# A change to a kernel

A Trainium2 kernel in raw Bass. Each change is traced through the code before it is run; then its result is given, and at the end why.

## The inputs

From the reference program:

~~~python
D_MODEL = 1024
BATCH = 1
SEQ = 512
DEPTH = 1
HEAD_DIM = 64
NORM_EPS = 1e-6
RWKV_HEADS = 8
RWKV_WIDTH = RWKV_HEADS * HEAD_DIM
LORA_DECAY = 64
LORA_AAA = 64
LORA_GATE = 128
RWKV_COLS = 3 * RWKV_WIDTH + LORA_DECAY + LORA_AAA + LORA_GATE
RWKV_SPLITS = (RWKV_WIDTH, 2 * RWKV_WIDTH, 3 * RWKV_WIDTH,
               3 * RWKV_WIDTH + LORA_DECAY, 3 * RWKV_WIDTH + LORA_DECAY + LORA_AAA)
RWKV_GN_EPS = 64e-5
CONV_WIDTH = 512
CONV_K = 3
CONV_COLS = 3 * CONV_WIDTH
ATTN_GROUPS = ((128, 1), (512, 4), (2048, 16))
HEADS_PER_GROUP = 4
ATTN_HEADS = HEADS_PER_GROUP * len(ATTN_GROUPS)
ATTN_WIDTH = ATTN_HEADS * HEAD_DIM
ATTN_COLS = 3 * ATTN_WIDTH
ATTN_OUT_WIDTH = HEADS_PER_GROUP * HEAD_DIM
ALIBI_MAX_EXP = 8.0
N_BRANCH = 3
GATE_COLS = N_BRANCH * D_MODEL
IN_COLS = RWKV_COLS + CONV_COLS + ATTN_COLS + GATE_COLS
IN_SPLITS = (RWKV_COLS, RWKV_COLS + CONV_COLS, RWKV_COLS + CONV_COLS + ATTN_COLS)
D_FF = ((8 * D_MODEL + 767) // 768) * 256
~~~

The reference program's inputs, by name, type and shape:

~~~text
x: float32 [1, 512, 1024]
norm_mix_pre: float32 [1, 1024]
norm_mix_post: float32 [1, 1024]
norm_ffn_pre: float32 [1, 1024]
norm_ffn_post: float32 [1, 1024]
w_in: float32 [1, 1024, 8704]
rwkv_mu: float32 [1, 1792]
rwkv_w0: float32 [1, 512]
rwkv_w_up: float32 [1, 64, 512]
rwkv_a0: float32 [1, 512]
rwkv_a_up: float32 [1, 64, 512]
rwkv_g_up: float32 [1, 128, 512]
rwkv_k_k: float32 [1, 512]
rwkv_k_a: float32 [1, 512]
rwkv_r_k: float32 [1, 8, 64]
rwkv_ln_w: float32 [1, 512]
rwkv_ln_b: float32 [1, 512]
conv_w: float32 [1, 3, 512]
w_branch: float32 [1, 1280, 1024]
w_out: float32 [1, 1024, 1024]
w_ffn_in: float32 [1, 1024, 5632]
w_ffn_out: float32 [1, 2816, 1024]
~~~

## The kernel

This version passes the check below. Parts that the changes do not touch are left out, as marked.

~~~python
import math
from contextlib import ExitStack
import concourse.bass as bass
from concourse import mybir
def hybrid_layer(nc, x, norm_mix_post, norm_ffn_pre, norm_ffn_post, w_in, rwkv_w_up, rwkv_a_up, rwkv_g_up,
                 rwkv_ln_w, rwkv_ln_b, w_branch, w_out, w_ffn_in, w_ffn_out, x_t, channel_params, out, spill):
    F = mybir.dt.float32
    R = mybir.dt.float32r
    I32 = mybir.dt.int32
    ALU = mybir.AluOpType
    ACT = mybir.ActivationFunctionType
    AX = mybir.AxisListType.X
    P = 128
    SEQ, D = x.shape[1], x.shape[2]
    NT = SEQ // P
    KT = D // P
    HD = 64
    RW = rwkv_ln_w.shape[1]
    NH = RW // HD
    NJ = RW // P
    CW = 512
    CJ = CW // P
    HG, NG, NK = 4, 3, 2
# ... lines 24 to 27 left out
    FT = w_ffn_out.shape[1] // P
# ... lines 29 to 32 left out
    CONV_T = 0
# ... lines 34 to 40 left out
    PITCH = SEQ + PAD
    LEVELS = 6
    SC = 256
    SLOT = KT * SC
    N_RWKV = RT * P // SC
    N_WIN = w_in.shape[2] // SC
    PER_T = 6
    LO_PARTS = 4
    S_REST = N_RWKV + NT * PER_T
    N_LEFT = N_WIN - S_REST
    N_MERGE, N_OUT, N_FIN, N_FOUT = D // SC, KT // 2, FT, FT // 2
    S_ATT = N_WIN + 1
# ... lines 53 to 59 stand in the diff
    C_A0 = C_W0 + NJ
    C_KK = C_A0 + NJ
    C_KA = C_KK + NJ
    C_RK = C_KA + NJ
    C_CONV = C_RK + NJ
    C_PRE = C_CONV + 3 * CJ
# ... lines 66 to 69 left out
    PIECES = [(0, 1), (1, 2), (2, 3), (3, 4), (4, 6), (6, KT)]
# ... lines 71 to 73 left out
    with ExitStack() as ctx:
        top = [(nc.sbuf_base + 127) // 128 * 128]
        def size(shape):
            return (4 * math.prod(shape[1:]) + 31) // 32 * 32
        def fixed(name, shape, dt=F):
            t = nc.alloc_sbuf_tensor_at(name, shape, dt, offset=top[0])
            top[0] += size(shape)
            return t
# ... lines 82 to 87 stand in the diff
        causal_chunk = fixed("causal_chunk", [P, 4, HD])
        AT_RUN = top[0]
        chunk_run = fixed("chunk_run", [P, SEQ])
        head_rows = nc.alloc_sbuf_tensor_at("head_rows", [P, 2 * P], F, offset=top[0])
# ... lines 92 to 94 left out
        AT_LORA = top[0]
# ... lines 96 to 102 left out
        def arena(name, shape, offset, dt=F):
            assert ARENA + offset + size(shape) <= nc.sbuf_usable_end, (name, offset)
            return nc.alloc_sbuf_tensor_at(name, shape, dt, offset=ARENA + offset), offset + size(shape)
# ... lines 106 to 110 left out
        AT_Q = up32(ATT_T * PITCH * 4)
        y_c, AT_TAIL = arena("y_c", [P, 2, SEQ], AT_YC)
        causal, _ = arena("causal", [P, 2, P], AT_Q)
        wide_mask, _ = arena("wide_mask", [P, LEVELS, HD], AT_Q + 4 * 2 * P)
# ... lines 115 to 124 left out
        bias_win, _ = arena("bias_win", [P, HG, 2 * P], AT_YC)
# ... lines 126 to 134 left out
        skip_f, _ = arena("skip_f", [P, P], AT_ROWS + 4 * 2 * NJ * P)
        weights, _ = arena("weights", [P, NK, SEQ], AT_TAIL)
# ... lines 137 to 142 left out
        yb_lo, _ = arena("yb_lo", [P, CJ, PITCH], CONV_T * PITCH4, R)
# ... lines 144 to 157 left out
        wt, _ = arena("wt", [P, NH, HD], o)
        cum, o = arena("cum", [P, NJ, P], e)
        tt, _ = arena("tt", [P, NH, HD], e)
# ... lines 161 to 163 left out
        qb, _ = arena("qb", [P, NH, HD // 2], o)
        sq, o = arena("sq", [P, NJ, P], e)
        xs, _ = arena("xs", [P, NH, HD], e)
# ... lines 167 to 177 left out
        y_a, _ = arena("y_a", [P, NJ, SEQ], (o + 512 + 511) // 512 * 512)
# ... lines 179 to 186 left out
        assert o <= (AT_TAIL + 4 * (5 * NH * HD + NJ * P + 2 * RW) + 512 + 511) // 512 * 512
        x_in, o = arena("x_in", [P, NT, D], AT_C)
        gain_mix, o = arena("gain_mix", [P, D], o)
        x_gained, o = arena("x_gained", [P, NT, D], o)
# ... lines 191 to 205 stand in the diff
        class Signal:
            def __init__(self, name, per=1):
                self.sem, self.per = ctx.enter_context(nc.semaphore(name)), per
            def at(self, turn=0, k=0):
                return turn * self.per + k + 1
        def sem(name):
            return ctx.enter_context(nc.semaphore(name))
        raw_loaded = [sem("raw_loaded_even"), sem("raw_loaded_odd")]
        hi_ready, lo_ready, slot_used = sem("hi_ready"), sem("lo_ready"), sem("slot_used")
        piece_loaded = [sem(f"piece_loaded_{i}") for i in range(len(PIECES))]
        second_loaded = [sem(f"second_loaded_{i}") for i in range(len(PIECES) - 1)] + [raw_loaded[1]]
# ... lines 217 to 223 left out
        win_loaded, dil_loaded, conv_loaded = sem("win_loaded"), sem("dil_loaded"), sem("conv_loaded")
# ... lines 225 to 230 left out
        gain_ffn_loaded = sem("gain_ffn_loaded")
# ... lines 232 to 237 left out
        turned, h_hi_ready, h_lo_ready = sem("turned"), sem("h_hi_ready"), sem("h_lo_ready")
# ... lines 239 to 246 left out
        xm_ready, lora_ready, gate_ready = Signal("xm_ready"), Signal("lora_ready"), Signal("gate_ready")
        z_done, g_done = Signal("z_done"), Signal("g_done")
        z_ready, sig_ready, sums_run, exps_ready = Signal("z_ready"), Signal("sig_ready"), Signal("sums_run"), Signal("exps_ready")
        kk_ready, sq_ready, ssq_done, ssq_ready = Signal("kk_ready"), Signal("sq_ready"), Signal("ssq_done"), Signal("ssq_ready")
        norm_ready, ops_ready, g_ready, rk_ready = Signal("norm_ready"), Signal("ops_ready"), Signal("g_ready"), Signal("rk_ready")
        toks_done, toks_ready, bonus_done = Signal("toks_done"), Signal("toks_ready"), Signal("bonus_done")
        mt_done, mt_ready = Signal("mt_done", NH // 2), Signal("mt_ready", NH // 2)
        pairs_ready, halves_ready = Signal("pairs_ready"), Signal("halves_ready")
        excess_done, excess_turned = Signal("excess_done", LEVELS - 1), Signal("excess_turned", LEVELS - 2)
        cross_done, cross_ready = Signal("cross_done"), Signal("cross_ready")
        w_done, w_ready = Signal("w_done"), Signal("w_ready")
        x_done, x_ready = Signal("x_done", 2), Signal("x_ready", 2)
        u_done, u_ready = Signal("u_done", 2), Signal("u_ready", 2)
        s_done, s_ready = Signal("s_done", 2), Signal("s_ready", 2)
        y_done = Signal("y_done", 2)
        y_mid, y_sq, y_var = Signal("y_mid"), Signal("y_sq"), Signal("y_var")
        y_std, y_ready, y_turned, y_a_ready = Signal("y_std"), Signal("y_ready"), Signal("y_turned"), Signal("y_a_ready")
# ... lines 264 to 266 left out
        att_merged, pair_merged, merged_ready = sem("att_merged"), sem("pair_merged"), sem("merged_ready")
        branch_read = sem("branch_read")
        z_tile_done, z_root, x1_ready = sem("z_tile_done"), sem("z_root"), sem("x1_ready")
# ... lines 270 to 275 stand in the diff
            return proj[:, j0:j0 + n, lo:lo + width]
        def head_of(gi, hh, which):
            rows, j = slice(HD * (hh % 2), HD * (hh % 2) + HD), hh // 2
# ... lines 279 to 285 left out
        def lo_of(n, q=LO_PARTS - 1):
            return n * LO_PARTS + (q + 1)
# ... lines 288 to 296 left out
        at = lambda h, c: c if h < NH // 2 else 1 - c
# ... lines 298 to 328 left out
        assert SUMS == QUARTER
        top_of = lambda kind, t=slice(0, NT): small[:, 0:NK * NT * HG].rearrange("p (g t h) -> p g t h", g=NK, t=NT)[:, kind, t]
# ... lines 331 to 336 stand in the diff
        def turn_bank(t, half):
            return (0, 2, 0, 0)[t] + half
        def turned_half(t, half):
            return ps[:, turn_bank(t, half)].rearrange("p (k c) -> p k c", c=P)
        class Chain:
            def __init__(self, eng, s):
                self.eng, self.sem, self.base, self.k, self.per, self.turn = eng, s, 0, 0, 0, 0
            def link(self, ins):
                self.k += 1
                ins.then_inc(self.sem, 1)
                self.eng.wait_ge(self.sem, self.turn * self.per + self.base + self.k)
            def loop(self, per):
                self.base, self.k, self.per = self.base + self.k, 0, per
            def begin(self, turn):
                self.turn, self.k = turn, 0
            def end(self, turns):
                assert self.k == self.per, (self.k, self.per)
                self.base, self.k, self.per, self.turn = self.base + self.per * turns, 0, 0, 0
        @block.sync
        def _(sp):
# ... lines 357 to 361 left out
            def load(n, parts):
                b = par(n)
                if not (isinstance(n, int) and n < 2):
                    sp.wait_ge(lo_ready, lo_of(n - 2))
                for dst, src in parts:
                    sp.dma_start(dst, src).then_inc(raw_loaded[b], 16)
# ... lines 368 to 418 left out
            sp.wait_ge(pv_done, N_PAIRS)
            sp.wait_ge(spilled[1 - last], SPILLED[1 - last])
            sp.wait_ge(spilled[last], SPILLED[last] - 16)
            sp.dma_start(g_att[:, 0:KT // 2], gate[2][:, 0:KT // 2]).then_inc(g_att_loaded[0], 16)
            sp.wait_ge(spilled[last], SPILLED[last])
            sp.dma_start(g_att[:, KT // 2:KT], gate[2][:, KT // 2:KT]).then_inc(g_att_loaded[1], 16)
            load_merge(1)
            sp.wait_ge(y_lo_ready, BT)
            load_gates(0)
            load_gates(1)
            for g in range(2, N_MERGE):
                load_merge(g)
                sp.wait_ge(pair_merged, g - 1)
                load_gates(g)
            for m in range(N_OUT):
                par.b = (S_OUT + m) % 2
                load(S_OUT + m, [(half2(par.b), wo[m])])
                if m == 0:
                    sp.wait_ge(slot_used, S_ATT + 1)
                    sp.dma_start(x_in[:], x[0].rearrange("(t p) d -> p t d", p=P)).then_inc(xin_loaded, 16)
                    sp.dma_start(gain_mix[:], norm_mix_post.broadcast_to((P, D))).then_inc(gains_loaded, 16)
                if m == 1:
# ... lines 441 to 456 stand in the diff
            value = 16 * (n // 2 + n % 2 + extra)
            if i is None:
                return value
            return i * (stride // 2 * (32 if n >= S_FIN else 16)) + value
        @block.gpsimd
        def _(pool):
            g = nc.gpsimd
            ch = Chain(pool, pool_chain)
            link = ch.link
            def low(n, b):
                pool.wait_ge(hi_ready, n + 1)
                for q in range(LO_PARTS):
                    c = slice(q * SLOT // LO_PARTS, (q + 1) * SLOT // LO_PARTS)
                    g.tensor_tensor(w_lo[:, b, c], w_raw[:, b, c], w_hi[:, b, c].bitcast(F), ALU.subtract).then_inc(lo_ready, 1)
            for i, (k0, k1) in enumerate(PIECES):
# ... lines 472 to 476 left out
                g.tensor_tensor(w_lo[:, 0, c], w_raw[:, 0, c], w_hi[:, 0, c].bitcast(F),
                                ALU.subtract).then_inc(piece_lo_ready if k1 < KT else lo_ready, 1 if k1 < KT else LO_PARTS)
# ... lines 479 to 530 left out
            g.iota(step_i[:], [[-1, P]], base=0, channel_multiplier=1).then_inc(dist_ready, 1)
            pool.wait_ge(y_a_ready.sem, NT)
            link(g.memset(head_rows[:], 1.0))
            for kind in range(NK):
                rows = head_rows[QUARTER * kind:QUARTER * (kind + 1)]
                link(g.affine_select(out=rows, in_=rows, compare_op=ALU.is_ge, fill=0.0, base=0,
                                     pattern=[[1, 2 * P]], channel_multiplier=-HD))
                last = g.affine_select(out=rows, in_=rows, compare_op=ALU.is_ge, fill=0.0, base=HD - 1,
                                       pattern=[[-1, 2 * P]], channel_multiplier=HD)
                if kind < NK - 1:
# ... lines 541 to 547 stand in the diff
        def _(act):
            s = nc.scalar
            ch = Chain(act, act_chain)
            link = ch.link
            def high(n, loaded, b):
                act.wait_ge(raw_loaded[b], loaded)
                if not (isinstance(n, int) and n < 2):
                    act.wait_ge(slot_used, n - 1)
                s.copy(w_hi[:, b], w_raw[:, b]).then_inc(hi_ready, 1)
            def root_mean_square(src, junk, c, root, squared, n, done):
                s.activation(junk, src, ACT.Square, accum_out=stat[:, c:c + 1]).then_inc(squared, 1)
                act.wait_ge(squared, n)
                s.activation(stat[:, root:root + 1], stat[:, c:c + 1], ACT.Sqrt, bias=stat[:, S_EPS:S_EPS + 1],
                             scale=1.0 / D).then_inc(done, 1)
            def z_root_of(t, turn, slots):
                if t < NT - 1:
                    act.wait_ge(z_tile_done, turn * (NT - 1) + t + 1)
                else:
                    act.wait_ge(slot_used, slots)
# ... lines 567 to 570 left out
            def high_turned(t):
                for half in range(2):
                    act.wait_ge(turned, 2 * t + half + 1)
                    s.copy(a_hi[:, 4 * half:4 * half + 4, t * P:(t + 1) * P], turned_half(t, half)).then_inc(h_hi_ready, 1)
# ... lines 575 to 784 left out
            for t in range(2 * NJ, BT):
                act.wait_ge(y_c_ready, t - 2 * NJ + 1)
                s.copy(y_hi(t), y_part(t)).then_inc(y_hi_ready, 1)
# ... lines 788 to 792 left out
            for g in range(N_MERGE):
# ... lines 794 to 797 left out
                s.copy(a_hi[:, 2 * g:2 * g + 2], merged[:, 2 * g:2 * g + 2]).then_inc(merged_ready, 1)
# ... lines 799 to 805 left out
            high(S_FIN, raw_value(S_FIN), S_FIN % 2)
            high_turned(1)
            z_root_of(2, 0, S_FIN)
            z_root_of(3, 0, S_FIN)
            high_turned(2)
            high(S_FIN + 1, raw_value(S_FIN + 1), (S_FIN + 1) % 2)
# ... lines 812 to 834 stand in the diff
            for t in range(NT + 1):
                if t < NT:
                    z_root_of(t, 1, N_SLOTS)
                if t > 0:
                    act.wait_ge(row_ready, t)
                    act.dma_start(out[0].rearrange("(t p) d -> t p d", p=P)[t - 1], x1[:, t - 1]).then_inc(out_stored, 16)
        @block.vector
        def _(dve):
            v = nc.vector
            ch = Chain(dve, dve_chain)
            link = ch.link
            def add_normed(t, xin, gain, dst, done):
# ... lines 847 to 850 left out
                v.tensor_tensor(dst[:, t], xin[:, t], row[:], ALU.add).then_inc(done, 1)
# ... lines 852 to 856 left out
            for k in range(KT):
                dve.wait_ge(b_hi_ready, k + 1)
                v.scalar_tensor_tensor(out=b_lo[:, k], in0=x_ct[:, k], scalar=pre[k], in1=b_hi[:, k].bitcast(F),
                                       op0=ALU.mult, op1=ALU.subtract).then_inc(b_lo_ready, 1)
# ... lines 861 to 1265 left out
            def x1_of(t):
                link(v.reciprocal(z_rstd(t), sigma(t)))
                v.scalar_tensor_tensor(out=x1[:, t], in0=x1[:, t], scalar=z_rstd(t), in1=x_in[:, t],
                                       op0=ALU.mult, op1=ALU.add).then_inc(x1_ready, 1)
# ... lines 1270 to 1289 left out
            for t in range(NT):
                dve.wait_ge(x1_root, t + 1)
                link(v.tensor_tensor(x_root(t), x_root(t), sigma(t), ALU.mult))
                link(v.reciprocal(x_root(t), x_root(t)))
# ... lines 1294 to 1325 stand in the diff
            for t in range(NT):
                add_normed(t, x1, gain_ffn, x1, row_ready)
        @block.tensor
        def _(pe):
            t_ = nc.tensor
            def three(dst, w0, w1, a0, a1, first, last):
                t_.matmul(dst, w0, a0, start=first, stop=False)
                t_.matmul(dst, w0, a1, start=False, stop=False)
                return t_.matmul(dst, w1, a0, start=False, stop=last)
            def part_ready(n, q):
                pe.wait_ge(lo_ready, lo_of(n, q))
            def by_channel(n, b, bank, ahi, alo, col_tiles=(0, 1)):
                wh = w_hi[:, b].rearrange("p (k c) -> p k c", k=KT)
                wl = w_lo[:, b].rearrange("p (k c) -> p k c", k=KT)
                for m in col_tiles:
                    c = slice(m * P, (m + 1) * P)
                    for k in range(KT):
                        if m == 0 and k % 2 == 0:
                            part_ready(n, k // 2)
                        last = three(ps[:, bank + m], wh[:, k, c], wl[:, k, c], ahi[:, k], alo[:, k], k == 0, k == KT - 1)
                return last
            def by_token(n, b, ahi, alo, first, final, t, ks=(0, 1), ready=False):
                wh = w_hi[:, b].rearrange("p (k c) -> p k c", k=2)
                wl = w_lo[:, b].rearrange("p (k c) -> p k c", k=2)
                s_ = slice(t * P, (t + 1) * P)
                for k in ks:
                    for half in range(2):
                        if not ready:
                            part_ready(n, 2 * k + half)
                        c = slice(half * SEQ, (half + 1) * SEQ)
                        last = three(ps[:, 2 * t + half], ahi(k)[:, s_], alo(k)[:, s_], wh[:, k, c], wl[:, k, c],
                                     first and k == 0, final and k == 1)
                return last
# ... lines 1359 to 1747 left out
            pe.wait_ge(h_lo_ready, 4)
# ... lines 1749 to 1754 left out
            pe.wait_ge(h_lo_ready, 2 * NT)
            first_ffn(late, 0, range(KT))
            first_ffn(late, 1, range(KT)).then_inc(slot_used, 1)
            n, par = S_FIN + 1, (S_FIN + 1) % 2
            by_channel(n, par, 2 * par, a_hi, a_lo, (0,))
            pe.wait_ge(diag_ready, NT)
            for t in range(NT):
# ... lines 1762 to 1784 stand in the diff
_INS = ["x", "norm_mix_post", "norm_ffn_pre", "norm_ffn_post", "w_in", "rwkv_w_up", "rwkv_a_up", "rwkv_g_up", "rwkv_ln_w", "rwkv_ln_b",
        "w_branch", "w_out", "w_ffn_in", "w_ffn_out", "x_t", "channel_params"]
_PARAMS = ["rwkv_mu", "rwkv_w0", "rwkv_a0", "rwkv_k_k", "rwkv_k_a", "rwkv_r_k", "conv_w", "norm_mix_pre", "norm_ffn_pre"]
def kernel(**inputs):
# ... lines 1789 to 1796 left out
    for name in _INS:
        a = _np.ascontiguousarray(laid[name])
        arrays[name] = a
        args.append(nc.dram_tensor(name, a.shape, mybir.dt.from_np(a.dtype), kind="ExternalInput").ap())
    shape = inputs["x"].shape
    args.append(nc.dram_tensor("out", shape, mybir.dt.float32, kind="ExternalOutput").ap())
    args.append(nc.dram_tensor("spill", ((inputs["w_in"].shape[2] - inputs["rwkv_mu"].shape[1]) // 128, 128, shape[1]), mybir.dt.float32, kind="Internal").ap())
# ... lines 1804 to 1806 left out
~~~

## The check

Each version is built for the chip and then run in the instruction-level simulator with its race detector on. The run must end, and the outputs must be finite and agree with the reference within bounds. A version can fail by a data race, a semaphore race, a deadlock, NaN or inf, wrong values, a read of memory that it has not written, or a refusal by the build. The simulator fills memory that was never written with NaN and refuses most reads of bytes that still belong to an earlier tile.

## Change 1, to the kernel above

~~~diff
--- before.py
+++ after.py
@@ -53,7 +53,9 @@
     S_MERGE = [N_WIN] + [S_ATT + g for g in range(1, N_MERGE)]
     S_OUT = N_WIN + N_MERGE + 1
     S_FIN = S_OUT + N_OUT
-    S_FOUT = S_FIN + N_FIN
+    N_PLAIN = 4
+    N_MIX = N_FIN - N_PLAIN
+    S_FOUT = S_FIN + N_PLAIN
     N_SLOTS = S_FOUT + N_FOUT
     C_MU = 0
     C_W0 = C_MU + RT
@@ -82,6 +84,7 @@
         w_raw = fixed("w_raw", [P, 2, SLOT])
         w_hi = fixed("w_hi", [P, 2, SLOT], R)
         w_lo = fixed("w_lo", [P, 2, SLOT], R)
+        AT_A = top[0]
         a_hi = fixed("a_hi", [P, KT, SEQ], R)
         a_lo = fixed("a_lo", [P, KT, SEQ], R)
         ident = fixed("ident", [P, P])
@@ -191,15 +194,42 @@
         gain_pre, o = arena("gain_pre", [P, D], o)
         gain_both, o = arena("gain_both", [P, D], o)
         f_all, o = arena("f_all", [P, FT, SEQ], 0)
-        f_hi, o = arena("f_hi", [P, 2, 2, SEQ], o, R)
-        f_lo, o = arena("f_lo", [P, 2, 2, SEQ], o, R)
-        x1, o = arena("x1", [P, NT, D], 2 * 4 * FT * SEQ)
-        gain_ffn, o = arena("gain_ffn", [P, D], o)
-        f_sig, e = arena("f_sig", [P, SEQ], o)
-        squares, e = arena("squares", [P, D], o)
-        row, _ = arena("row", [P, D], e)
-        f_gate, e = arena("f_gate", [P, SEQ], e)
-        f_up, e = arena("f_up", [P, SEQ], e)
+        BLK, HALF = KT // 2 * P, SEQ // 2
+        N_FORMS = 7
+        A11, S1, A12, S2, RS, S3, A22 = range(N_FORMS)
+        form_hi, form_lo = [], []
+        for i in range(N_FORMS):
+            t, o = arena(f"form_hi_{i}", [P, KT // 2, HALF], o, R)
+            form_hi.append(t)
+            t, o = arena(f"form_lo_{i}", [P, KT // 2, HALF], o, R)
+            form_lo.append(t)
+        AT_FORM = lambda i: 4 * FT * SEQ + i * 4 * KT * HALF
+        x1, _ = arena("x1", [P, NT, D], o)
+        squares, row_at = arena("squares", [P, D], AT_FORM(S3))
+        row, _ = arena("row", [P, D], row_at)
+        gain_ffn, _ = arena("gain_ffn", [P, D], AT_FORM(A22))
+        f_hi, f_lo = [], []
+        for i in range(2):
+            t, o = arena(f"f_hi_{i}", [P, 2, SEQ], AT_FORM(i), R)
+            f_hi.append(t)
+            t, o = arena(f"f_lo_{i}", [P, 2, SEQ], o, R)
+            f_lo.append(t)
+        a_norm, _ = arena("a_norm", [P, KT, SEQ], 4 * SEQ * 6)
+        s_raw, _ = arena("s_raw", [P, 4, KT // 2, HALF], 4 * SEQ * 14)
+        f_sig, o = arena("f_sig", [P, SEQ], AT_FORM(A22))
+        f_gate, o = arena("f_gate", [P, SEQ], o)
+        f_up, o = arena("f_up", [P, SEQ], o)
+        def turned_over(name, shape, offset, dt=F):
+            assert offset + size(shape) <= 2 * 4 * KT * SEQ
+            return nc.alloc_sbuf_tensor_at(name, shape, dt, offset=AT_A + offset), offset + size(shape)
+        late_hi, o = turned_over("late_hi", [P, 2, 3 * BLK], 0, R)
+        late_lo, o = turned_over("late_lo", [P, 2, 3 * BLK], o, R)
+        t4_raw, o = turned_over("t4_raw", [P, BLK], o)
+        gate_1, o = turned_over("gate_1", [P, HALF], o)
+        gate_2, o = turned_over("gate_2", [P, HALF], o)
+        up_2, o = turned_over("up_2", [P, HALF], o)
+        q5_sb, o = turned_over("q5_sb", [P, 2, HALF], o)
+        t12_raw = nc.alloc_sbuf_tensor_at("t12_raw", [P, 2 * BLK], F, offset=AT_RUN)
         x1_wide, o = arena("x1_wide", [P, NT, D], 0)
         z_gained, o = arena("z_gained", [P, 2, D], o)
         ps = ctx.enter_context(nc.psum_tensor("ps", [P, 8, SEQ], F))
@@ -270,6 +300,51 @@
         f_gate_ready, f_read = sem("f_gate_ready"), sem("f_read")
         silu_sig, f_act_ready, f_hi_ready, f_lo_ready = sem("silu_sig"), sem("f_act_ready"), sem("f_hi_ready"), sem("f_lo_ready")
         row_ready = sem("row_ready")
+        class Later:
+            def __init__(self, earlier, used):
+                self.sem, self.base = earlier, used
+        def after_turns(signal):
+            return Later(signal.sem, NT * signal.per)
+        a_copied = Later(conv_loaded, 16)
+        a_summed = [Later(sem(f"a_summed_{i}"), 0) for i in range(2)]
+        mix_loaded = [Later(second_loaded[i], 16) for i in range(2, 4)]
+        late_lo_landed = [Later(sem(f"late_lo_landed_{i}"), 0) for i in range(2)]
+        lo_groups = [[A11], [S1, A12], [S2, RS, S3], [A22]]
+        lo_group_landed = [sem(f"form_lo_landed_{i}") for i in range(len(lo_groups))]
+        group_of = lambda f: [f in group for group in lo_groups].index(True)
+        a_normed = after_turns(xm_ready)
+        s_made = after_turns(lora_ready)
+        form_hi_ready = after_turns(gate_ready)
+        form_neg_ready = after_turns(z_done)
+        b_hi_made = after_turns(g_done)
+        b_lo_made = after_turns(z_ready)
+        t1_made = after_turns(sig_ready)
+        t2_made = after_turns(sums_run)
+        t3_made = after_turns(exps_ready)
+        t4_made = after_turns(kk_ready)
+        t12_hi_made = after_turns(sq_ready)
+        t12_lo_made = after_turns(ssq_done)
+        t4_hi_made = after_turns(ssq_ready)
+        t4_lo_made = after_turns(norm_ready)
+        late_hi_made = after_turns(ops_ready)
+        late_neg_made = after_turns(g_ready)
+        late_lo_first = after_turns(rk_ready)
+        p1_done = after_turns(toks_done)
+        q5_done = after_turns(toks_ready)
+        c11_done = after_turns(bonus_done)
+        u2_done = after_turns(pairs_ready)
+        c12_done = after_turns(halves_ready)
+        u3_done = after_turns(cross_done)
+        c21_done = after_turns(cross_ready)
+        p1_kept = after_turns(w_done)
+        q5_kept = after_turns(w_ready)
+        y_less = after_turns(y_mid)
+        sig1_ready = after_turns(y_sq)
+        sig2_ready = after_turns(y_var)
+        gate1_made = after_turns(y_std)
+        f1_made = after_turns(y_turned)
+        gate2_made = after_turns(u_done)
+        up2_made = after_turns(s_done)
         SPILLED = [16 * sum(1 for n in range(N_RWKV, N_WIN) if (n - N_RWKV) % 2 == b) for b in range(2)]
         block = ctx.enter_context(nc.Block())
         def cols(j0, n=1, lo=PAD, width=SEQ):
@@ -331,6 +406,19 @@
         sum_of = lambda kind, t=slice(0, NT): small[:, SUMS:SUMS + NK * NT * HG].rearrange("p (g t h) -> p g t h", g=NK, t=NT)[:, kind, t]
         less_top = lambda u: small[:, 2 * SUMS + NT * (u % 4):2 * SUMS + NT * (u % 4) + NT]
         row_scale = g_up
+        EARLY, LATE = slice(0, HALF), slice(HALF, SEQ)
+        K1, K2 = slice(0, KT // 2), slice(KT // 2, KT)
+        a_block = {A11: a_norm[:, K1, EARLY], A12: a_norm[:, K2, EARLY], A22: a_norm[:, K2, LATE]}
+        s_block = {S1: s_raw[:, 0], S2: s_raw[:, 1], S3: s_raw[:, 2], RS: s_raw[:, 3]}
+        form_raw = lambda f: a_block[f] if f in a_block else s_block[f]
+        FORM_ORDER = [A11, S1, A12, S2, RS, S3, A22]
+        mix_buf = lambda s: (S_FOUT + s) % 2
+        x_bank = lambda s: (4, 1, 5)[s % 3]
+        y_mix_bank = lambda s: 6 + s % 2
+        z_mix_bank = lambda s: 2 + s % 2
+        x_ps = lambda s: ps[:, x_bank(s), 0:HALF]
+        y_ps = lambda s: ps[:, y_mix_bank(s), 0:HALF]
+        c11_ps = lambda s: ps[:, z_mix_bank(s), 0:HALF]
         row_diag = lora_up[:].rearrange("p (t c) -> p t c", t=NT)
         row_ones = chunk_run[:, 0:P]
         z_of = lambda t: ps[:, 2 * t:2 * t + 2].rearrange("p a b -> p (a b)")
@@ -441,16 +529,37 @@
                     sp.wait_ge(slot_used, S_OUT)
                     sp.wait_ge(pair_merged, N_MERGE)
                     sp.dma_start(gain_pre[:], norm_ffn_pre.broadcast_to((P, D))).then_inc(gains_loaded, 16)
-            sp.dma_start(gain_ffn[:], norm_ffn_post.broadcast_to((P, D))).then_inc(gain_ffn_loaded, 16)
-            wf2 = w_ffn_in[0].rearrange("(k p) (half n two c) -> n two half p k c", p=P, c=P, half=2, two=2)
-            with sp.Fori(0, N_FIN // 2, 1) as i:
-                for b in range(2):
-                    par.b = (S_FIN + b) % 2
-                    dst = w_raw[:, par.b].rearrange("p (k half c) -> p k half c", k=KT, half=2)
-                    load(i * 2 + (S_FIN + b), [(dst[:, :, 0], wf2[i, b, 0]), (dst[:, :, 1], wf2[i, b, 1])])
+            wf2 = w_ffn_in[0].rearrange("(k p) (half n c) -> n half p k c", p=P, c=P, half=2)
+            for n in range(N_PLAIN):
+                par.b = (S_FIN + n) % 2
+                dst = w_raw[:, par.b].rearrange("p (k half c) -> p k half c", k=KT, half=2)
+                if n == 2:
+                    sp.wait_ge(h_hi_ready, 2 * NT)
+                    sp.dma_start(a_norm[:], a_hi[:].bitcast(F)).then_inc(a_copied.sem, 16)
+                load(S_FIN + n, [(dst[:, :, 0], wf2[n, 0]), (dst[:, :, 1], wf2[n, 1])])
+            def mix_raw_free(s):
+                sp.wait_ge(b_lo_made.sem, b_lo_made.base + s + 1)
+                sp.wait_ge(t4_made.sem, t4_made.base + s + 1)
+                if s == 0:
+                    sp.wait_ge(late_lo_first.sem, late_lo_first.base + 1)
+                else:
+                    sp.wait_ge(late_lo_landed[s % 2].sem, late_lo_landed[s % 2].base + 16 * ((s + 1) // 2))
+            for s in range(N_MIX):
+                if s < 2:
+                    sp.wait_ge(lo_ready, lo_of(S_FOUT + s - 2))
+                else:
+                    mix_raw_free(s - 2)
+                dst = w_raw[:, mix_buf(s)].rearrange("p (half k c) -> p half k c", k=KT, half=2)
+                for half in range(2):
+                    sp.dma_start(dst[:, half], wf2[N_PLAIN + s, half]).then_inc(mix_loaded[s % 2].sem, 16)
             for m in range(N_FOUT):
                 par.b = (S_FOUT + m) % 2
+                if m < 2:
+                    mix_raw_free(N_MIX - 2 + m)
                 load(S_FOUT + m, [(half2(par.b), wd[m])])
+                if m == 1:
+                    sp.wait_ge(c21_done.sem, c21_done.base + N_MIX)
+                    sp.dma_start(gain_ffn[:], norm_ffn_post.broadcast_to((P, D))).then_inc(gain_ffn_loaded, 16)
             sp.wait_ge(out_stored, 16 * NT)
         def raw_value(n, i=None, stride=2):
             extra = sum(1 for m in range(S_FIN, min(n + 1, S_FOUT)) if m % 2 == n % 2)
@@ -541,7 +650,51 @@
                     link(last)
             last.then_inc(dist_ready, 1)
             pool.wait_ge(dist_ready, 3)
-            with pool.Fori(S_REST // 2 + 1, N_SLOTS // 2, 1) as i:
+            with pool.Fori(S_REST // 2 + 1, (S_FIN + 1) // 2, 1) as i:
+                for b in range(2):
+                    low(i * 2 + b, b)
+            def form_low(f):
+                pool.wait_ge(form_neg_ready.sem, form_neg_ready.base + FORM_ORDER.index(f) + 1)
+                pool.dma_start(form_lo[f][:], form_raw(f), accum_op=ALU.add).then_inc(lo_group_landed[group_of(f)], 16)
+            def b_low(s):
+                b = mix_buf(s)
+                pool.wait_ge(b_hi_made.sem, b_hi_made.base + s + 1)
+                g.tensor_tensor(w_lo[:, b, 0:2 * BLK], w_raw[:, b, 0:2 * BLK], w_hi[:, b, 0:2 * BLK].bitcast(F),
+                                ALU.subtract).then_inc(b_lo_made.sem, 1)
+            def t12_low(s):
+                b = mix_buf(s)
+                pool.wait_ge(t12_hi_made.sem, t12_hi_made.base + s + 1)
+                g.tensor_tensor(w_lo[:, b, 2 * BLK:], t12_raw[:], w_hi[:, b, 2 * BLK:].bitcast(F),
+                                ALU.subtract).then_inc(t12_lo_made.sem, 1)
+            def late_low(s):
+                pool.wait_ge(late_neg_made.sem, late_neg_made.base + s)
+                pool.dma_start(late_lo[:, s % 2, 0:2 * BLK], w_raw[:, mix_buf(s), 2 * BLK:],
+                               accum_op=ALU.add).then_inc(late_lo_landed[s % 2].sem, 16)
+            low(S_FIN + 1, (S_FIN + 1) % 2)
+            pool.wait_ge(a_copied.sem, a_copied.base + 16)
+            pool.wait_ge(h_lo_ready, 2 * NT)
+            for half, k in enumerate((K1, K2)):
+                pool.dma_start(a_norm[:, k], a_lo[:, k].bitcast(F), accum_op=ALU.add).then_inc(a_summed[half].sem, 16)
+            low(S_FIN + 2, (S_FIN + 2) % 2)
+            form_low(A11)
+            low(S_FIN + 3, (S_FIN + 3) % 2)
+            form_low(S1)
+            form_low(A12)
+            b_low(0)
+            form_low(S2)
+            t12_low(0)
+            form_low(RS)
+            form_low(S3)
+            b_low(1)
+            t12_low(1)
+            late_low(1)
+            form_low(A22)
+            for n in range(N_MIX - 2):
+                b_low(n + 2)
+                t12_low(n + 2)
+                late_low(n + 2)
+            low(S_FOUT, S_FOUT % 2)
+            with pool.Fori((S_FOUT + 1) // 2, N_SLOTS // 2, 1) as i:
                 for b in range(2):
                     low(i * 2 + b, b)
         @block.scalar
@@ -812,23 +965,127 @@
             high_turned(3)
             for t in range(NT):
                 x1_root_of(t)
-            def ffn_in(i):
-                for b in range(2):
-                    n = i * 2 + b
-                    act.wait_ge(f_gate_ready, n + 1)
-                    s.activation(f_sig[:], f_gate[:], ACT.Sigmoid).then_inc(silu_sig, 1)
-                    high(n + S_FIN + 2, raw_value(S_FIN + 2 + b, i) if not isinstance(i, int) else raw_value(S_FIN + 2 + b + 2 * i),
-                         (S_FIN + b) % 2)
+            def plain_sigmoid(n):
+                act.wait_ge(f_gate_ready, n + 1)
+                s.activation(f_sig[:], f_gate[:], ACT.Sigmoid).then_inc(silu_sig, 1)
+            def plain_high(n):
+                high(S_FIN + n, raw_value(S_FIN + n), (S_FIN + n) % 2)
+            def form_high(f):
+                if f in a_block:
+                    act.wait_ge(a_normed.sem, a_normed.base + 2 if f == A11 else 4)
+                else:
+                    act.wait_ge(s_made.sem, s_made.base + (S1, S2, S3, RS).index(f) + 1)
+                s.copy(form_hi[f][:], form_raw(f)).then_inc(form_hi_ready.sem, 1)
+                s.activation(form_lo[f][:], form_raw(f), ACT.Copy, scale=-1.0).then_inc(form_neg_ready.sem, 1)
+            def b_high(m):
+                b = mix_buf(m)
+                act.wait_ge(mix_loaded[m % 2].sem, mix_loaded[m % 2].base + 32 * (m // 2 + 1))
+                if m < 2:
+                    act.wait_ge(slot_used, S_FOUT + m - 1)
+                else:
+                    act.wait_ge(c11_done.sem, c11_done.base + m - 1)
+                s.copy(w_hi[:, b, 0:2 * BLK], w_raw[:, b, 0:2 * BLK]).then_inc(b_hi_made.sem, 1)
+            def t12_high(m):
+                act.wait_ge(t2_made.sem, t2_made.base + m + 1)
+                if m >= 2:
+                    act.wait_ge(u2_done.sem, u2_done.base + m - 1)
+                s.copy(w_hi[:, mix_buf(m), 2 * BLK:], t12_raw[:]).then_inc(t12_hi_made.sem, 1)
+            def late_high(m):
+                b = mix_buf(m)
+                act.wait_ge(t3_made.sem, t3_made.base + m + 1)
+                if m < 2:
+                    act.wait_ge(slot_used, S_FOUT)
+                else:
+                    act.wait_ge(u3_done.sem, u3_done.base + m - 1)
+                s.copy(late_hi[:, m % 2, 0:2 * BLK], w_raw[:, b, 2 * BLK:]).then_inc(late_hi_made.sem, 1)
+                if m > 0:
+                    s.activation(late_lo[:, m % 2, 0:2 * BLK], w_raw[:, b, 2 * BLK:], ACT.Copy, scale=-1.0).then_inc(late_neg_made.sem, 1)
+            def t4_high(m):
+                act.wait_ge(t4_made.sem, t4_made.base + m + 1)
+                if m < 2:
+                    act.wait_ge(slot_used, S_FOUT)
+                else:
+                    act.wait_ge(c21_done.sem, c21_done.base + m - 1)
+                s.copy(late_hi[:, m % 2, 2 * BLK:], t4_raw[:]).then_inc(t4_hi_made.sem, 1)
+            def keep_p1(m):
+                act.wait_ge(p1_done.sem, p1_done.base + m + 1)
+                if m < 2:
+                    act.wait_ge(f_read, N_PLAIN - 1)
+                else:
+                    act.wait_ge(gate1_made.sem, gate1_made.base + m - 1)
+                s.copy(c11_ps(m), x_ps(m)).then_inc(p1_kept.sem, 1)
+            def keep_q5(m):
+                act.wait_ge(q5_done.sem, q5_done.base + m + 1)
+                if m < 2:
+                    act.wait_ge(slot_used, S_FOUT)
+                else:
+                    act.wait_ge(up2_made.sem, up2_made.base + m - 1)
+                s.copy(q5_sb[:, m % 2], y_ps(m)).then_inc(q5_kept.sem, 1)
+            def sigmoid_1(m):
+                act.wait_ge(c11_done.sem, c11_done.base + m + 1)
+                if m > 0:
+                    act.wait_ge(f1_made.sem, f1_made.base + m)
+                s.activation(gate_1[:], c11_ps(m), ACT.Sigmoid).then_inc(sig1_ready.sem, 1)
+            def sigmoid_2(m):
+                act.wait_ge(c21_done.sem, c21_done.base + m + 1)
+                if m > 0:
+                    act.wait_ge(f_act_ready, N_PLAIN + m)
+                s.activation(gate_2[:], x_ps(m), ACT.Sigmoid).then_inc(sig2_ready.sem, 1)
             def f_high(m):
                 act.wait_ge(f_act_ready, 2 * m + 2)
                 if m >= 2:
                     act.wait_ge(slot_used, S_FOUT + m - 1)
-                s.copy(f_hi[:, m % 2], f_all[:, 2 * m:2 * m + 2]).then_inc(f_hi_ready, 1)
-            with act.Fori(0, N_FIN // 2 - 1, 1) as i:
-                ffn_in(i)
-            f_high(0)
-            f_high(1)
-            ffn_in(N_FIN // 2 - 1)
+                else:
+                    freed = (p1_done, q5_done)[m]
+                    act.wait_ge(freed.sem, freed.base + N_MIX)
+                s.copy(f_hi[m % 2][:], f_all[:, 2 * m:2 * m + 2]).then_inc(f_hi_ready, 1)
+            def first_out_high(m):
+                act.wait_ge(u2_done.sem, u2_done.base + N_MIX - 1 + m)
+                high(S_FOUT + m, raw_value(S_FOUT + m), (S_FOUT + m) % 2)
+            plain_sigmoid(0)
+            plain_high(2)
+            form_high(A11)
+            plain_sigmoid(1)
+            plain_high(3)
+            form_high(S1)
+            form_high(A12)
+            plain_sigmoid(2)
+            b_high(0)
+            form_high(S2)
+            t12_high(0)
+            form_high(RS)
+            form_high(S3)
+            b_high(1)
+            plain_sigmoid(3)
+            keep_p1(0)
+            t12_high(1)
+            keep_q5(0)
+            late_high(0)
+            t4_high(0)
+            sigmoid_1(0)
+            late_high(1)
+            form_high(A22)
+            for n in range(N_MIX):
+                if n > 0:
+                    sigmoid_1(n)
+                if n + 2 < N_MIX:
+                    b_high(n + 2)
+                if n + 1 < N_MIX:
+                    keep_p1(n + 1)
+                if n + 2 < N_MIX:
+                    t12_high(n + 2)
+                else:
+                    first_out_high(n + 2 - N_MIX)
+                if n > 0:
+                    sigmoid_2(n - 1)
+                if n + 1 < N_MIX:
+                    t4_high(n + 1)
+                    keep_q5(n + 1)
+                if n + 2 < N_MIX:
+                    late_high(n + 2)
+                else:
+                    f_high(n + 2 - N_MIX)
+            sigmoid_2(N_MIX - 1)
             for m in range(2, N_FOUT):
                 high(S_FOUT + m, raw_value(S_FOUT + m), (S_FOUT + m) % 2)
                 f_high(m)
@@ -1294,32 +1551,115 @@
                 v.tensor_scalar(row_diag[:, t], ident[:], x_root(t), None, ALU.mult).then_inc(diag_ready, 1)
             dve.wait_ge(rows_spread, 1)
             link(v.tensor_copy(row_scale[:], ps[:, 4]))
-            def ffn_in(i):
-                for b in range(2):
-                    n = i * 2 + b
-                    bank = (S_FIN + b) % 2 * 2
-                    dve.wait_ge(slot_used, n + S_FIN + 1)
-                    v.tensor_tensor(f_gate[:], ps[:, bank], row_scale[:], ALU.mult).then_inc(f_gate_ready, 1)
-                    v.tensor_tensor(f_up[:], ps[:, bank + 1], row_scale[:], ALU.mult).then_inc(f_read, 1)
-                    dve.wait_ge(f_read, n + 1)
-                    link(v.tensor_tensor(f_up[:], f_up[:], f_gate[:], ALU.mult))
-                    dve.wait_ge(silu_sig, n + 1)
-                    by_pair = f_all[:].rearrange("p (n two) t -> p n two t", two=2)
-                    v.tensor_tensor(by_pair[:, i, b], f_up[:], f_sig[:], ALU.mult).then_inc(f_act_ready, 1)
-                    dve.wait_ge(f_act_ready, n + 1)
+            def plain_act(n):
+                bank = (S_FIN + n) % 2 * 2
+                dve.wait_ge(slot_used, n + S_FIN + 1)
+                v.tensor_tensor(f_gate[:], ps[:, bank], row_scale[:], ALU.mult).then_inc(f_gate_ready, 1)
+                v.tensor_tensor(f_up[:], ps[:, bank + 1], row_scale[:], ALU.mult).then_inc(f_read, 1)
+                dve.wait_ge(f_read, n + 1)
+                link(v.tensor_tensor(f_up[:], f_up[:], f_gate[:], ALU.mult))
+                dve.wait_ge(silu_sig, n + 1)
+                v.tensor_tensor(f_all[:, n], f_up[:], f_sig[:], ALU.mult).then_inc(f_act_ready, 1)
+                dve.wait_ge(f_act_ready, n + 1)
+            def norm(j):
+                if j % 2 == 0:
+                    dve.wait_ge(a_summed[j // 2].sem, a_summed[j // 2].base + 16)
+                k = slice(2 * j, 2 * j + 2)
+                v.tensor_tensor(a_norm[:, k], a_norm[:, k], row_scale[:].unsqueeze(1).broadcast_to((P, 2, SEQ)),
+                                ALU.mult).then_inc(a_normed.sem, 1)
+            def mixed_forms():
+                dve.wait_ge(a_normed.sem, a_normed.base + 4)
+                late_1, late_2 = a_norm[:, K1, LATE], a_norm[:, K2, LATE]
+                v.tensor_tensor(s_block[S1], late_1, late_2, ALU.subtract).then_inc(s_made.sem, 1)
+                dve.wait_ge(s_made.sem, s_made.base + 1)
+                v.tensor_tensor(s_block[S2], s_block[S1], a_block[A11], ALU.subtract).then_inc(s_made.sem, 1)
+                v.tensor_tensor(s_block[S3], a_block[A11], late_1, ALU.subtract).then_inc(s_made.sem, 1)
+                dve.wait_ge(s_made.sem, s_made.base + 2)
+                v.tensor_tensor(s_block[RS], s_block[S2], a_block[A12], ALU.add).then_inc(s_made.sem, 1)
+            def raw_block(s, i):
+                return w_raw[:, mix_buf(s), i * BLK:(i + 1) * BLK]
+            def t12(s):
+                dve.wait_ge(mix_loaded[s % 2].sem, mix_loaded[s % 2].base + 32 * (s // 2 + 1))
+                if s > 0:
+                    dve.wait_ge(t12_lo_made.sem, t12_lo_made.base + s)
+                    dve.wait_ge(t4_made.sem, t4_made.base + s)
+                v.tensor_tensor(t12_raw[:, 0:BLK], raw_block(s, 0), raw_block(s, 2), ALU.add).then_inc(t1_made.sem, 1)
+                dve.wait_ge(t1_made.sem, t1_made.base + s + 1)
+                v.tensor_tensor(t12_raw[:, BLK:], t12_raw[:, 0:BLK], raw_block(s, 3), ALU.add).then_inc(t2_made.sem, 1)
+            def t3(s):
+                v.tensor_tensor(raw_block(s, 2), raw_block(s, 2), raw_block(s, 3), ALU.add).then_inc(t3_made.sem, 1)
+            def t4(s):
+                dve.wait_ge(t2_made.sem, t2_made.base + s + 1)
+                if s > 0:
+                    dve.wait_ge(t4_lo_made.sem, t4_lo_made.base + s)
+                v.tensor_tensor(t4_raw[:], t12_raw[:, BLK:], raw_block(s, 1), ALU.add).then_inc(t4_made.sem, 1)
+            def t4_low(s):
+                dve.wait_ge(t4_hi_made.sem, t4_hi_made.base + s + 1)
+                v.tensor_tensor(late_lo[:, s % 2, 2 * BLK:], t4_raw[:], late_hi[:, s % 2, 2 * BLK:].bitcast(F),
+                                ALU.subtract).then_inc(t4_lo_made.sem, 1)
+            def first_late_low():
+                dve.wait_ge(late_hi_made.sem, late_hi_made.base + 1)
+                v.tensor_tensor(late_lo[:, 0, 0:2 * BLK], w_raw[:, mix_buf(0), 2 * BLK:], late_hi[:, 0, 0:2 * BLK].bitcast(F),
+                                ALU.subtract).then_inc(late_lo_first.sem, 1)
+            def gate_of_1(s):
+                dve.wait_ge(sig1_ready.sem, sig1_ready.base + s + 1)
+                v.tensor_tensor(gate_1[:], c11_ps(s), gate_1[:], ALU.mult).then_inc(gate1_made.sem, 1)
+            def less_u2(s):
+                dve.wait_ge(u2_done.sem, u2_done.base + s + 1)
+                dve.wait_ge(q5_kept.sem, q5_kept.base + s + 1)
+                v.tensor_tensor(y_ps(s), q5_sb[:, s % 2], x_ps(s), ALU.subtract).then_inc(y_less.sem, 1)
+            def act_1(s):
+                dve.wait_ge(c12_done.sem, c12_done.base + s + 1)
+                dve.wait_ge(gate1_made.sem, gate1_made.base + s + 1)
+                v.tensor_tensor(f_all[:, N_PLAIN + s, EARLY], y_ps(s), gate_1[:], ALU.mult).then_inc(f1_made.sem, 1)
+            def up_of_2(s):
+                dve.wait_ge(u3_done.sem, u3_done.base + s + 1)
+                if s > 0:
+                    dve.wait_ge(f_act_ready, N_PLAIN + s)
+                v.tensor_tensor(up_2[:], q5_sb[:, s % 2], x_ps(s), ALU.subtract).then_inc(up2_made.sem, 1)
+            def act_2(s):
+                dve.wait_ge(sig2_ready.sem, sig2_ready.base + s + 1)
+                v.tensor_tensor(gate_2[:], x_ps(s), gate_2[:], ALU.mult).then_inc(gate2_made.sem, 1)
+                dve.wait_ge(gate2_made.sem, gate2_made.base + s + 1)
+                dve.wait_ge(up2_made.sem, up2_made.base + s + 1)
+                dve.wait_ge(f1_made.sem, f1_made.base + s + 1)
+                v.tensor_tensor(f_all[:, N_PLAIN + s, LATE], up_2[:], gate_2[:], ALU.mult).then_inc(f_act_ready, 1)
             def f_low(m):
                 dve.wait_ge(f_hi_ready, m + 1)
-                v.tensor_tensor(f_lo[:, m % 2], f_all[:, 2 * m:2 * m + 2], f_hi[:, m % 2].bitcast(F),
+                v.tensor_tensor(f_lo[m % 2][:], f_all[:, 2 * m:2 * m + 2], f_hi[m % 2][:].bitcast(F),
                                 ALU.subtract).then_inc(f_lo_ready, 1)
-            ch.loop(2)
-            with dve.Fori(0, N_FIN // 2 - 1, 1) as i:
-                ch.begin(i)
-                ffn_in(i)
-            ch.begin(N_FIN // 2 - 1)
-            f_low(0)
-            f_low(1)
-            ffn_in(N_FIN // 2 - 1)
-            ch.end(N_FIN // 2)
+            plain_act(0)
+            for j in range(4):
+                norm(j)
+            plain_act(1)
+            mixed_forms()
+            plain_act(2)
+            t12(0)
+            t3(0)
+            plain_act(3)
+            t4(0)
+            t12(1)
+            first_late_low()
+            t4_low(0)
+            t3(1)
+            t4(1)
+            for n in range(N_MIX):
+                gate_of_1(n)
+                less_u2(n)
+                if n + 2 < N_MIX:
+                    t12(n + 2)
+                    t3(n + 2)
+                if n > 0:
+                    act_2(n - 1)
+                if n + 1 < N_MIX:
+                    t4_low(n + 1)
+                if n + 2 < N_MIX:
+                    t4(n + 2)
+                act_1(n)
+                up_of_2(n)
+                if n + 2 >= N_MIX:
+                    f_low(n + 2 - N_MIX)
+            act_2(N_MIX - 1)
             for m in range(2, N_FOUT):
                 f_low(m)
             dve.wait_ge(gain_ffn_loaded, 16)
@@ -1762,23 +2102,96 @@
                 last = t_.matmul(ps[:, 4, t * P:(t + 1) * P], row_ones, row_diag[:, t], start=True, stop=True)
             last.then_inc(rows_spread, 1)
             by_channel(n, par, 2 * par, a_hi, a_lo, (1,)).then_inc(slot_used, 1)
-            def ffn_in(i):
-                for b in range(2):
-                    n = i * 2 + b
-                    pe.wait_ge(f_read, n - 1)
-                    par = (S_FIN + b) % 2
-                    by_channel(n + S_FIN, par, 2 * par, a_hi, a_lo).then_inc(slot_used, 1)
-            with pe.Fori(1, N_FIN // 2, 1) as i:
-                ffn_in(i)
-            pe.wait_ge(f_read, N_FIN - 1)
-            last_pair = (S_FOUT - 1) % 2
-            for m in range(N_FOUT):
+            for n in range(2, N_PLAIN):
+                pe.wait_ge(f_read, n - 1)
+                by_channel(n + S_FIN, (S_FIN + n) % 2, 2 * ((S_FIN + n) % 2), a_hi, a_lo).then_inc(slot_used, 1)
+            def block_product(dst, hi, lo, at, f, first):
+                for k in range(KT // 2):
+                    c = slice(at + k * P, at + (k + 1) * P)
+                    t_.matmul(dst, hi[:, c], form_hi[f][:, k], start=first and k == 0, stop=False, skip_group_check=not first)
+                    t_.matmul(dst, hi[:, c], form_lo[f][:, k], start=False, stop=False, skip_group_check=not first)
+                    last = t_.matmul(dst, lo[:, c], form_hi[f][:, k], start=False, stop=k == KT // 2 - 1, skip_group_check=not first)
+                return last
+            def early_product(s, dst, i, f, first=False):
+                b = mix_buf(s)
+                return block_product(dst, w_hi[:, b], w_lo[:, b], i * BLK, f, first)
+            def late_product(s, dst, i, f):
+                return block_product(dst, late_hi[:, s % 2], late_lo[:, s % 2], i * BLK, f, False)
+            def form_ready(s, f):
+                if s == 0:
+                    pe.wait_ge(lo_group_landed[group_of(f)], 16 * len(lo_groups[group_of(f)]))
+            def p1(s):
+                form_ready(s, A11)
+                pe.wait_ge(b_lo_made.sem, b_lo_made.base + s + 1)
+                if s >= 3:
+                    pe.wait_ge(gate2_made.sem, gate2_made.base + s - 2)
+                else:
+                    pe.wait_ge(f_read, N_PLAIN if s == 1 else 2)
+                early_product(s, x_ps(s), 0, A11, True).then_inc(p1_done.sem, 1)
+            def q5(s):
+                form_ready(s, S1)
+                pe.wait_ge(t12_lo_made.sem, t12_lo_made.base + s + 1)
+                if s >= 2:
+                    pe.wait_ge(f1_made.sem, f1_made.base + s - 1)
+                early_product(s, y_ps(s), 2, S1, True).then_inc(q5_done.sem, 1)
+            def c11(s):
+                form_ready(s, A12)
+                pe.wait_ge(p1_kept.sem, p1_kept.base + s + 1)
+                early_product(s, c11_ps(s), 1, A12).then_inc(c11_done.sem, 1)
+            def u2(s):
+                form_ready(s, S2)
+                early_product(s, x_ps(s), 3, S2).then_inc(u2_done.sem, 1)
+            def c12(s):
+                form_ready(s, RS)
+                if s == 0:
+                    pe.wait_ge(late_lo_first.sem, late_lo_first.base + 1)
+                else:
+                    pe.wait_ge(late_lo_landed[s % 2].sem, late_lo_landed[s % 2].base + 16 * ((s + 1) // 2))
+                pe.wait_ge(y_less.sem, y_less.base + s + 1)
+                late_product(s, y_ps(s), 1, RS).then_inc(c12_done.sem, 1)
+            def u3(s):
+                form_ready(s, S3)
+                late_product(s, x_ps(s), 0, S3).then_inc(u3_done.sem, 1)
+            def c21(s):
+                form_ready(s, A22)
+                pe.wait_ge(t4_lo_made.sem, t4_lo_made.base + s + 1)
+                pe.wait_ge(up2_made.sem, up2_made.base + s + 1)
+                late_product(s, x_ps(s), 2, A22).then_inc(c21_done.sem, 1)
+            def ffn_out(m, t, ready):
+                last = by_token(S_FOUT + m, (S_FOUT + m) % 2, lambda k: f_hi[m % 2][:, k], lambda k: f_lo[m % 2][:, k],
+                                m == 0, m == N_FOUT - 1, t, ready=ready)
+                return last
+            p1(0)
+            q5(0)
+            c11(0)
+            for s in range(N_MIX - 1):
+                u2(s)
+                p1(s + 1)
+                if s > 0:
+                    c21(s - 1)
+                q5(s + 1)
+                c12(s)
+                u3(s)
+                c11(s + 1)
+            s = N_MIX - 1
+            u2(s)
+            c21(s - 1)
+            pe.wait_ge(f_lo_ready, 1)
+            pe.wait_ge(gate1_made.sem, gate1_made.base + N_MIX)
+            ffn_out(0, 1, False)
+            c12(s)
+            u3(s)
+            pe.wait_ge(gate2_made.sem, gate2_made.base + N_MIX - 1)
+            ffn_out(0, 0, True)
+            c21(s)
+            pe.wait_ge(f1_made.sem, f1_made.base + N_MIX)
+            ffn_out(0, 3, True)
+            pe.wait_ge(gate2_made.sem, gate2_made.base + N_MIX)
+            ffn_out(0, 2, True).then_inc(slot_used, 1)
+            for m in range(1, N_FOUT):
                 pe.wait_ge(f_lo_ready, m + 1)
-                for i, t in enumerate((2, 3, 1 - last_pair, last_pair) if m == 0 else range(NT)):
-                    if m == 0 and t == last_pair:
-                        pe.wait_ge(f_read, N_FIN)
-                    last = by_token(S_FOUT + m, (S_FOUT + m) % 2, lambda k: f_hi[:, m % 2, k], lambda k: f_lo[:, m % 2, k],
-                                    m == 0, m == N_FOUT - 1, t, ready=i > 0)
+                for t in range(NT):
+                    last = ffn_out(m, t, t > 0)
                     if m == N_FOUT - 1 and t < NT - 1:
                         last.then_inc(z_tile_done, 1)
                 last.then_inc(slot_used, 1)
~~~

### Trace

1. Hunks in order.
 - Constants: N_PLAIN=4, N_MIX=18, S_FOUT 65→47, N_SLOTS 76→58 (FT=22, S_FIN=43).
 - SBUF: AT_A; seven form_hi/form_lo pairs; x1, squares, row, gain_ffn, f_hi/f_lo, f_sig/f_gate/f_up moved; a_norm and s_raw inside f_all; late_hi, late_lo, t4_raw, gate_1, gate_2, up_2, q5_sb over a_hi/a_lo; t12_raw at AT_RUN.
 - Semaphores: eight new ones; others reused above a base.
 - PSUM maps: x banks 4,1,5; y banks 6,7; c11 banks 2,3.
 - sync: four plain loads, a_norm copy, 18 mixed loads, later gain_ffn.
 - gpsimd: split low loop, accumulating DMAs.
 - scalar, vector, tensor: plain slots, then seven products per mixed slot, then ffn_out.

2. Sizes. f_all takes 45056 B. The forms take 14·4096=57344, reaching 102400, and x1 ends at 118784. The old layout reached 118784 through `row`, so the arena top does not grow. An S3 form pair is 8192 B, exactly squares+row. f_sig, f_gate and f_up need 6144 of A22's 8192.

3. Is the algebra right? Raw blocks are G1,G2,U1,U2 (gate and up, each K half). T1=G1+U1, T2=T1+U2, T3=U1+U2, T4=T2+G2. S1=A21-A22, S2=S1-A11, S3=A11-A21, RS=S2+A12.
 - x = A11G1 + S2·T2 after u2. y = S1T1-x = -A21U2+A22U2+A11U1+A11U2; adding RS·U2 gives A11U1+A12U2, the early up.
 - x+S3·T3 = A21G1-A22T2; q5 minus that is A21U1+A22U2, the late up. Adding A22·T4 gives A21G1+A22G2.
 - c11 = P1+A12G2. All four are right. Indices match: late block 1 is U2, late block 0 is T3.

4. Does `start=False` add onto engine-written PSUM? The PSUM page of the Trainium skill says ScalarE and VectorE do not change has_written, and a matmul adds only where the bit is set. Banks 2,3 were last written by plain slot n=2 over all 512 columns with start on k=0, leaving the bits set; keep_p1 then copies and c11 adds. No later start touches them until ffn_out. In y_ps, q5 starts columns 0:256, less_u2 rewrites them, c12 adds. The x_ps chain starts in p1. Every accumulation finds set bits.

5. The wait `act.wait_ge(a_normed.sem, a_normed.base + 2 if f == A11 else 4)` parses as (base+2) or plain 4. With base 4, A12 and A22 wait for something already true; 8 was needed. Can A12 be read too early? ACT runs form_high(S1) first, waiting for `s_made.base + 1`; DVE issues S1 only after `dve.wait_ge(a_normed.sem, a_normed.base + 4)`. So both blocks are complete by then. The line is faulty but shielded.

6. Form A22 overwrites f_sig/f_gate/f_up. Before it ACT waits in late_high(1) for t3_made 2; t3(1) follows plain_act(3), which ends with `dve.wait_ge(f_act_ready, n + 1)`. Safe.

7. Is f_all slot 6 (start of a_norm) written too soon? act_1(2) needs c12(2), issued after c21(0), which waits for A22's lo group. That group's DMA is the last reader of a_norm; S2/RS/S3 landed before u2(0). Closed.

8. w_raw, w_hi, w_lo. mix_raw_free(s) waits b_lo_made, t4_made and the late lo: s=1→16, s=2→16, s=3→32, s=4→32, matching late_low counts per parity. Mixed loads wait for `lo_of(S_FOUT + s - 2)`=slots 45,46. w_hi blocks 0–1 wait for c11(m-2), blocks 2–3 for u2(m-2); first_out_high(0) waits u2_done 17 (s=16, buffer 1), (1) waits 18. raw_value(47)=16·(24+2): 24 odd loads, two doubled. raw_value(48)=16·(24+2). Pool slots: 32..43, 44,45,46,47, 48..57; each once.

9. PSUM reuse. p1(1) in bank 1 waits f_read 4; p1(3) waits gate2_made 1, x(0)'s last read. q5(2) waits f1_made 1. keep_p1(2) waits gate1_made 1. q5_sb waits up2_made. At the end: banks 2,3 wait gate1 18; banks 0,1 wait gate2 17 (s=16 is bank 1); banks 6,7 wait f1 18; banks 4,5 wait gate2 18. less_u2 has one PSUM input. No two engines meet in a bank.

10. Late buffers over a_hi/a_lo: late_high and keep_q5 wait slot_used 47; t4(0) follows plain_act(3), which waits 47; the DMA reads of a_hi/a_lo ended before norm. f_hi[0] is on A11 after p1_done 18, f_hi[1] on S1 after q5_done 18. gain_ffn waits c21_done 18.

11. Deadlock? First trip: first_late_low needs late_high(0), behind t12_high(1), which needs t12(1), already issued. n=0: t4_low(1) needs t4_high(1), behind t12_high(2), which needs t12(2), earlier on DVE. n=1: keep_p1(2) needs p1(2), which needs b_low(2); t12(3) needs t12_lo 3 and t4_made 3, both from trip 0; the same shape holds to n=15. Last: PE waits f_lo_ready 1 before c12(17); f_low(0) comes in trip 16 and needs f_high(0), which needs p1_done 18, already issued. first_out_high(1) needs load 48, which needs t4_made 18 from trip 15. sigmoid_2(16) follows. No cycle.

12. Accumulating DMAs: form_lo first holds -round(raw), then raw is added after form_neg_ready, order A11..A22 equal on both engines. The DMA page allows accumulate and cast on the GpSimd queue only, and float32r destinations cast; these are issued there. Groups wait for full sums 16,32,48,16. For the a_norm sum the pool waits `a_copied.base + 16` first. Whether the builder takes accumulate with a cast is not shown.

13. The a_norm copy waits only for `h_hi_ready, 2 * NT`. It covers 12288..28672: x1_wide tile 3, z_gained and, if AT_C is below 28672, part of x_in, which x1_of reads on DVE. The x1_wide transposes end before high_turned(3). AT_C and x1_of's place are in lines left out, so this stays open. Likewise squares at 86016 against gain_both, and whether t12_raw's second 2048 B is only lora_up (spent after rows_spread) or reaches row_scale.

14. Reused semaphores rest on exactly NT·per old increments; those lines are left out, though the declared `per` fits each base.

15. Weighing: no printed line yields a fault; the mis-parenthesised wait is covered by s_made. The riskiest new access is ACT's read of a_norm for A12, closed by DVE's wait for base+4 before S1. What remains is a possible race through hidden offsets around the a_norm copy. The forecast is a pass, with a data race as the main alternative.

Verdict before the run: it passes the check (chance of passing: 73 in 100).

### Result

The version passed the check. It also gave the right result on a Trainium2 chip.

## Why change 1 passed

A near version failed with a data race:

~~~text
RaceCondition: Single-core race (core 0)
WRITE(t4_raw_167) without proper synchronization with prior op READ(a_lo_53) which is PE instruction #3609, but this WRITE is only synchronized with PE instructions through #3571.
Prior Instruction I-7786 :  PE Matmult out=[dt.float32@ps_set+512:[[4096, 128], [1, 512]]] in=[dt.float32r@a_lo_53_set+2048:[[4096, 128], [1, 512]], dt.float32r@w_hi_50_set+1152:[[4096, 128], [1, 128]]] start_tensor_calc=False stop_tensor_calc=False tile_size=(128, 128) tile_position=(0, 0) 
[cut]
~~~

From that version to this one:

~~~diff
--- before.py
+++ after.py
@@ -1637,6 +1637,6 @@
             t12(0)
             t3(0)
+            plain_act(3)
             t4(0)
-            plain_act(3)
             t12(1)
             first_late_low()
~~~

The easiest break is `t4_raw`, which `turned_over` places over `a_lo`. It starts 24576 B past `AT_A`. `a_lo` starts at 16384 B, so the write begins 8192 B into it, at k=4. The last plain slot, 46, still reads `a_lo`.

`t4(0)` itself waits only on `t2_made`, which says nothing about that slot's matmuls. Here `plain_act(3)` stands before it on the vector queue. Its `dve.wait_ge(slot_used, n + S_FIN + 1)` waits for 47, which PE posts on slot 46's last matmul.

The near version issued `t4(0)` before `plain_act(3)`, so the newest such wait was `plain_act(2)`'s, for 46. Its message names exactly this pair: WRITE(t4_raw_167) against a PE READ(a_lo_53). The operand `a_lo_53_set+2048` is k=4 (4·512), and `w_hi_50_set+1152` is buffer 0, k=4, second column tile (4·256+128). That fits slot 46, since 46 % 2 is 0. The read is PE instruction #3609, while the write was ordered only through #3571.

The rule, from the code and the message, is that a write over a reused buffer needs a wait covering the last matmul that reads it. `late_high`, `t4_high` and `keep_q5` carry their own wait for `S_FOUT`, which is 47. `t4` has none and depends on its place in the queue.

The trace in hindsight. The forecast was right. Step 10 decided it: "t4(0) follows plain_act(3), which waits 47" is the protection that the near version lacks. Step 14 is false in "Reused semaphores rest on exactly NT·per old increments": `a_copied` and both `mix_loaded` reuse semaphores with a base of 16. The other recounted wait values hold.

Step 5's mis-grouped wait is in the passing version. It is harmless there, because `form_high(S1)` comes first and S1 is made after all four `norm` calls.

Step 13 (the `a_norm` copy, `squares`, `t12_raw`) and step 14 rested on left-out lines. Step 12 left the accumulate into float32r open. The pass settles these for the build and the simulator, and the chip run gave the right result.

To carry over. When a change lays new buffers over operands that matmuls still read, check for each first write which wait covers the last such matmul. Where the writer has no wait of its own, check what precedes it on its queue.
